# A change to a kernel

A Trainium2 kernel in raw Bass for eight cores. Each change is traced through the code before it is run; then its result is given, and at the end why.

## The inputs

From the reference program:

~~~python
D_MODEL = 1024
BATCH = 16
SEQ = 2048
DEPTH = 1
DEC_BATCH = 32
DEC_SEQ = 32
PAST_LEN = 2048
CHUNK = 64
D_LRU = D_MODEL
N_LRU_HEADS = 16
LRU_BLOCK = D_LRU // N_LRU_HEADS
LRU_C = 8.0
CONV_W = 4
POOL_WINDOWS = (2, 4, 8, 16)
N_POOL_GROUPS = len(POOL_WINDOWS)
D_POOL = D_MODEL // 2
POOL_GROUP = D_POOL // N_POOL_GROUPS
POOL_OUT_GROUP = D_MODEL // N_POOL_GROUPS
POOL_STATE = max(POOL_WINDOWS) - 1
D_PLE = 256
EPS = 1e-6
SPLITS = (D_LRU, 2 * D_LRU, 2 * D_LRU + D_POOL, 2 * D_LRU + D_POOL + D_MODEL,
          2 * D_LRU + D_POOL + 2 * D_MODEL)
IN_COLS = 2 * D_LRU + D_POOL + 3 * D_MODEL
kernel_name = "hybrid_rglru_pool_streaming_step"
def setup_inputs(seed: int = 0) -> dict:
    key = jax.random.key(seed)
    ks = jax.random.split(key, 32)
    f32 = jnp.float32
    nrm = lambda k, shape, s: jax.random.normal(k, shape, f32) * s
    a0 = jax.random.uniform(ks[13], (DEPTH, D_LRU), f32, 0.9, 0.999)
    s = a0 ** (1.0 / LRU_C)
    lru_lambda = jnp.log(s) - jnp.log1p(-s)
    return {
        "x_prompt": nrm(ks[0], (BATCH, SEQ, D_MODEL), 1.0),
        "x_sample": nrm(ks[1], (DEC_BATCH, DEC_SEQ, D_MODEL), 1.0),
        "p_prompt": nrm(ks[2], (DEPTH, BATCH, SEQ, D_PLE), 1.0),
        "p_sample": nrm(ks[3], (DEPTH, DEC_BATCH, DEC_SEQ, D_PLE), 1.0),
        "state_conv": nrm(ks[4], (DEPTH, DEC_BATCH, CONV_W - 1, D_LRU), 1.0),
        "state_lru": nrm(ks[5], (DEPTH, DEC_BATCH, D_LRU), 0.5),
        "state_pool": nrm(ks[6], (DEPTH, DEC_BATCH, POOL_STATE, D_POOL), 1.0),
        "norm_mix": 1.0 + nrm(ks[7], (DEPTH, D_MODEL), 0.05),
        "w_in": nrm(ks[8], (DEPTH, D_MODEL, IN_COLS), D_MODEL ** -0.5),
        "conv_w": nrm(ks[9], (DEPTH, CONV_W, D_LRU), CONV_W ** -0.5),
        "conv_b": nrm(ks[10], (DEPTH, D_LRU), 0.02),
        "w_rg_a": nrm(ks[11], (DEPTH, N_LRU_HEADS, LRU_BLOCK, LRU_BLOCK), LRU_BLOCK ** -0.5),
        "b_rg_a": nrm(ks[12], (DEPTH, D_LRU), 0.02),
        "w_rg_i": nrm(ks[14], (DEPTH, N_LRU_HEADS, LRU_BLOCK, LRU_BLOCK), LRU_BLOCK ** -0.5),
        "b_rg_i": nrm(ks[15], (DEPTH, D_LRU), 0.02),
        "lru_lambda": lru_lambda,
        "w_pool": nrm(ks[16], (DEPTH, N_POOL_GROUPS, POOL_GROUP, POOL_OUT_GROUP), POOL_GROUP ** -0.5),
        "b_pool": nrm(ks[17], (DEPTH, N_POOL_GROUPS, POOL_OUT_GROUP), 0.02),
        "pool_scale": 1.0 + nrm(ks[18], (DEPTH, D_MODEL), 0.1),
        "w_out": nrm(ks[19], (DEPTH, D_MODEL, D_MODEL), D_MODEL ** -0.5),
        "norm_ple": 1.0 + nrm(ks[20], (DEPTH, D_MODEL), 0.05),
        "w_ple_gate": nrm(ks[21], (DEPTH, D_MODEL, D_MODEL), D_MODEL ** -0.5),
        "w_ple": nrm(ks[22], (DEPTH, D_PLE, D_MODEL), D_PLE ** -0.5),
        "final_norm": 1.0 + nrm(ks[23], (D_MODEL,), 0.05),
    }
~~~

## The kernel

This version passes the check below. Parts that the changes do not touch are left out, as marked.

~~~python
import numpy as np
from contextlib import ExitStack
import concourse.bass as bass
import concourse.mybir as mybir
from concourse.bass_utils import run_bass_kernel_spmd
F32 = mybir.dt.float32
BF16 = mybir.dt.bfloat16
AF = mybir.ActivationFunctionType
ALU = mybir.AluOpType
NCORES = 8
EPS = 1e-6
D = 1024
IN_COLS = 5632
NM = IN_COLS // 128
RING_N = 10
NSTAGE = 6
LOOK = 7
SAMPLE = 8
G2, CW, CB, BA, BI, LAM, BP, PSC = 8, 16, 48, 56, 64, 72, 80, 88
HBA, HBI, CL, HCL, BPS = 0, 8, 16, 24, 32
EVEN = dict(halo=-0.5618, xl=0.0, copy=0.0597, save=0.5928, gl=0.1655, conv=0.1166, ml=0.2069, tgl=0.2685,
            tml=0.4572, sml=0.6266, gates=1.2168, tri=1.33, exp=2.321, ti=1.5711, min=2.3304, sqrt=2.5586,
# ... lines 23 to 25 left out
ODD = dict(halo=-0.2559, xl=0.0, copy=0.0412, save=1.1518, gl=0.0998, conv=0.2148, ml=0.2853, tgl=0.1658,
# ... lines 27 to 30 left out
OUT = dict(pb=0.68, o=0.5518, cadd=0.6414, cast=0.8392, csq=1.0673, crs=1.3206, t=1.273, pgm=2.29, th=2.4607,
           f=2.4914, gate=2.5127, res=2.52, ysq=3.0178, yrs=3.1065, fin=3.4123, store=3.7054)
L_STEPS = (("halo", "pool"), ("xl", "pe"), ("copy", "act"), ("save", "pool"), ("gl", "pe"), ("conv", "dve"),
           ("ml", "pe"), ("tgl", "act"), ("tml", "act"), ("sml", "dve"), ("xcb", "act"), ("gates", "pe"),
           ("tri", "act"), ("exp", "act"), ("ti", "dve"), ("min", "dve"), ("a2", "act"), ("sqrt", "act"),
           ("scan", "dve"), ("out", "pool"))
Q1_STEPS = (("xphalo", "pool"), ("xp", "pe"), ("xpcopy", "act"), ("win", "dve"), ("psave", "pool"), ("pl", "dve"))
Q2_STEPS = (("gp", "pe"), ("mp", "pe"), ("tgp", "act"), ("pg", "pe"), ("tmp", "act"), ("smp", "dve"),
            ("spg", "dve"), ("add", "pool"))
ENGINES = ("pe", "act", "dve", "pool", "sp")
TWO_BANKS = ("gates", "o", "pgm", "f", "wp", "sc")
EMPTIES = {("act", "copy"): ("xl",), ("act", "tgl"): ("gl",), ("act", "tml"): ("ml",), ("act", "tri"): ("gates",),
           ("act", "xpcopy"): ("xp",), ("act", "tgp"): ("gp",), ("act", "tmp"): ("mp",), ("dve", "spg"): ("pg",),
           ("dve", "cadd"): ("o",), ("act", "th"): ("pgm",), ("dve", "gate"): ("f",), ("act", "acp"): ("atr",),
           ("act", "stcp"): ("st",), ("dve", "cv"): ("cv",), ("dve", "wp"): ("wp",), ("dve", "sc"): ("sc",)}
W_COL = dict(xl=0, gl=8, ml=28, xp=16, gp=20, mp=36)
def ntiles(S):
    return 1 if S == SAMPLE else 4
A_TILES = [(S, j) for S in range(9) for j in range(ntiles(S))]
A_ORDER = list(range(16)) + [32] + list(range(16, 32))
NAT = len(A_TILES)
def base(S):
    return 20 + 8 * (S - 2)
def l_slot(S, c):
    if S == SAMPLE:
        return base(3 + c // 2) + c
    return 2 * c + S if S < 2 else base(S) + c
def q1_slot(S, g):
    if S == SAMPLE:
        return base(3 + g) + 2 * g + 1
    return 4 * g + S if S < 2 else base(S) + 2 * g + 1
def q2_slot(S, c):
    if S == SAMPLE:
        return base(3 + c // 2) + c + 2
    return 2 * c + 2 + S if S < 2 else base(S) + c + 2
def host(S, c, per=2):
    return 3 + c // per if S == SAMPLE else 0 if S < 2 else S
def plan():
    ev = []
    def at(tau, eng, step, it=0):
        ev.append((tau, len(ev), eng, step, it))
    for S in range(9):
        late = 0.003 if S == SAMPLE else 0.0
        for c in range(8):
            t = l_slot(S, c)
            F = ODD if t % 2 else EVEN
            for step, eng in L_STEPS:
                at(t + F[step] + late, eng, step, (S, c))
            t = q2_slot(S, c)
            F = ODD if t % 2 else EVEN
            for step, eng in Q2_STEPS:
                at(t + F[step] + late, eng, step, (S, c))
        for g in range(4):
            t = q1_slot(S, g)
            F = ODD if t % 2 else EVEN
            for step, eng in Q1_STEPS:
                at(t + F["win" if step == "psave" else step] + late, eng, step, (S, g))
    def a_tile(k, t2, sq, sc):
        i = A_ORDER.index(k)
        at(sq, "act", "asq", k)
# ... lines 91 to 109 left out
    for S in range(3, 8):
        for j, d in enumerate((-6, -4, -2, -1)):
            t2 = base(S) + d
            F = ODD if t2 % 2 else EVEN
# ... lines 114 to 125 left out
        for step, eng in (("pb", "pool"), ("o", "pe"), ("cadd", "dve"), ("cast", "dve"), ("csq", "act"), ("crs", "dve"),
                          ("t", "sp"), ("pgm", "pe"), ("th", "act"), ("f", "pe"), ("gate", "dve"),
                          ("res", "dve" if pi >= 29 else "pool"), ("ysq", "act"), ("yrs", "dve"), ("fin", "dve"),
                          ("store", "sp")):
# ... lines 130 to 134 left out
    for S, t in ((3, base(3) + 10.45), (7, base(7) + 12.0773), (SAMPLE, base(6) + 11.31)):
# ... lines 136 to 160 left out
    for tau, _, eng, step, it in ev:
        if step in W_COL:
# ... lines 163 to 171 left out
    def load(tau):
        nonlocal n_load, seq
        if n_load < NM and n_load < n + NSTAGE:
            at2.append((tau, 10 ** 6 + seq, "sp", "wload", n_load))
            n_load += 1
            seq += 1
# ... lines 178 to 206 left out
        _, _, eng, step, it = what
# ... lines 208 to 219 left out
    order = {e: [] for e in ENGINES}
# ... lines 221 to 226 left out
    for tau, _, eng, step, it in ev:
# ... lines 228 to 236 left out
    return order, fetch, index, last, [k for k, _ in c_order], banks
def c_buf(pi):
    return ("x", pi - 29) if 29 <= pi < 32 else ("r", pi % 3)
def build_program(stop=None):
    nc = bass.Bass("TRN2", target_bir_lowering=False)
    es = ExitStack()
    def din(name, shape, dt=F32):
        return nc.dram_tensor(name, shape, dt, kind="ExternalInput").ap()
    def dout(name, shape):
        return nc.dram_tensor(name, shape, F32, kind="ExternalOutput").ap()
# ... lines 247 to 278 left out
    d_wsc = nc.dram_tensor("win_bf16", [NM, 128, 1024], BF16, kind="Internal").ap()
    def sb(name, shape, dt=F32):
        return es.enter_context(nc.sbuf_tensor(name, shape, dt))[:]
    WOUT = sb("wout", [128, 8 * 1024], BF16)
    WPG = sb("wpg", [128, 8 * 1024], BF16)
    WPE = sb("wpe", [128, 2 * 1024], BF16)
    WA = sb("wa", [128, 8 * 128], BF16)
    WI = sb("wi", [128, 8 * 128], BF16)
    WPOOL = sb("wpool", [128, 4 * 256], BF16)
    G3 = sb("g3bc", [128, 1024])
    G1BC = sb("g1bc", [128, 1024])
    IDF = sb("identf", [128, 128])
    IDB = sb("identb", [128, 128], BF16)
    CV = sb("cvec", [128, 96])
    CV2 = sb("cvec2", [128, 40])
    INVC = sb("invc", [128, 4 * 16])
    NEGH = sb("negh", [128, 1])
    SC16 = sb("sc16", [128, 8 * 16])
    SP60 = sb("sp60", [128, 4 * 60])
    CONVH = [sb("convh%d" % c, [128, 3]) for c in range(8)]
    HST = [sb("hst%d" % c, [128, 1]) for c in range(8)]
    POOLH = [sb("poolh%d" % g, [128, 15]) for g in range(4)]
    STP = sb("stgp", [128, 92])
    STS = sb("stgs", [128, 4 * 92])
    XS = [sb("xs%d" % i, [128, 1024]) for i in range(3)]
    XRT = sb("xrt", [128, 4 * 1024])
    XR = [XRT[:, i * 1024:(i + 1) * 1024] for i in range(3)]
    TGC = XRT[:, 3072:4096]
    UB = [sb("ub%d" % i, [128, 1024], BF16) for i in range(2)]
    U2 = [sb("u2_%d" % i, [128, 1024], BF16) for i in range(2)]
    JUNK = sb("junk", [128, 1024], BF16)
    UT = [sb("ut%d" % i, [128, 8 * 512], BF16) for i in range(2)]
    MG = [sb("mg%d" % i, [128, 8 * 512], BF16) for i in range(2)]
    UTS = sb("uts", [128, 8 * 128], BF16)
    MGS = sb("mgs", [128, 8 * 128], BF16)
    RING = [sb("wr%d" % i, [128, 1024], BF16) for i in range(RING_N)]
    WKT = sb("wk", [128, 14 * 512])
    WKTS = sb("wks", [128, 12 * 128])
    XLW = [sb("xlw%d" % i, [128, 515]) for i in range(2)]
    XPW = sb("xpw", [128, 16 + 527])
    XLWS = sb("xlws", [128, 4 * 35])
    XPWS = sb("xpws", [128, 4 * 63])
    SA = sb("sa", [128, 543])
    SAS = sb("sas", [128, 4 * 63])
    XCB = [sb("xcb%d" % i, [128, 512], BF16) for i in range(2)]
    XCBS = [sb("xcbs%d" % i, [128, 128], BF16) for i in range(2)]
    PL = [sb("pl%d" % i, [128, 512], BF16) for i in range(2)]
    PLS = sb("pls", [128, 128], BF16)
    T16 = sb("t16", [128, 16])
    STA = [sb("sta%d" % i, [128, 4]) for i in range(5)]
    STC = [sb("stc%d" % i, [128, 4]) for i in range(5)]
    U2T = [sb("u2t%d" % i, [128, 8 * 128], BF16) for i in range(2)]
    P32 = [sb("p32_%d" % i, [128, 256]) for i in range(2)]
    PB = [sb("pb%d" % i, [128, 256], BF16) for i in range(2)]
    PT = [sb("pt%d" % i, [128, 256], BF16) for i in range(2)]
    ps_t = es.enter_context(nc.psum_tensor("psum", [128, 8 * 512], F32))
    PS = [ps_t[:, i * 512:(i + 1) * 512] for i in range(8)]
# ... lines 336 to 342 left out
    sc16_v = SC16.rearrange("p (c n) -> p c n", c=8)
    sp60_v = SP60.rearrange("p (g n) -> p g n", g=4)
    wpgf = WPG.bitcast(F32)
    WPGST = [wpgf[:, h * 1024:(h + 1) * 1024] for h in range(4)]
    WST = [WPGST[0], WPGST[1], XR[0], WPGST[2], WPGST[3], XR[1]]
    UST = [XR[2], TGC]
    mg0f = MG[0].bitcast(F32)
    MG0ST = [mg0f[:, h * 1024:(h + 1) * 1024] for h in range(2)]
    def ring(t, width, first, n):
        return [t[:, (first + i) * width:(first + i + 1) * width] for i in range(n)]
    ACC, TR, TI, AA, TM, TG = (ring(WKT, 512, f, n) for f, n in ((0, 2), (2, 2), (4, 2), (6, 2), (10, 3), (13, 1)))
    TG2, TM2 = (ring(WKT, 512, f, 1) for f in (8, 9))
    ACCS, TRS, TIS, AAS, TMS, TGS = (ring(WKTS, 128, f, n)
# ... lines 356 to 359 left out
    VS = TM[1]
    S1 = WKTS[:, 0:1024]
    S2 = UTS.bitcast(F32)
    order, fetch, index, last_use, c_tiles, banks = plan()
    rank = {}
    for eng in ENGINES:
        n = {}
        for step, it in order[eng]:
            n[step] = n.get(step, 0) + 1
            rank[step, it] = n[step]
    def R(step, *it):
        return rank[step, it if len(it) > 1 else it[0]]
    l_list = sorted(((S, c) for S in range(8) for c in range(8)), key=lambda v: l_slot(*v))
    q1_list = sorted(((S, g) for S in range(8) for g in range(4)), key=lambda v: q1_slot(*v))
    q2_list = sorted(((S, c) for S in range(8) for c in range(8)), key=lambda v: q2_slot(*v))
    def back(items, it, n):
        items = [(SAMPLE, i) for i in range(8)] if it[0] == SAMPLE else items
        i = items.index(it) - n
        return items[i] if i >= 0 else None
    def turn(items, it, n):
        return (it[1] if it[0] == SAMPLE else items.index(it)) % n
    names = ("warm g1row ones idf idb spread g1bc vs0 wgz negh xpz "
             "asq ars apow asc atr acp "
             "halo xl copy acc0 save gl conv ml tgl tml sml xcb gates tri exp ti min a2 sqrt mul scan hst out "
             "xphalo xp xpcopy win psave pl gp mp tgp pg tmp smp spg add "
             "pb o cadd cast csq crs cpow pgm th f gate resp resd ysq yrs ypow fin "
             "st stcp stst cv cvd cve cvf iota cvg inv wg wpmm wp scmm sc "
             "vecs wgld wpld scld g3 woutld wpeld wpg wcast_act wcast_dve").split()
    s = {n: es.enter_context(nc.semaphore(n)) for n in names}
    def slots(name, n):
        return [es.enter_context(nc.semaphore("%s%d" % (name, i))) for i in range(n)]
# ... lines 391 to 401 left out
    def xbuf(i):
        return XS[i] if i < 3 else MG0ST[i - 3] if i < 5 else (XR[2], TGC, X7)[i - 5] if i < 8 else XS[(i - 8) % 3]
    def xin(i):
        return (s_x[i], 16) if i < 8 else (s_x[(i - 8) % 3], 16 * (2 + (i - 8) // 3))
    def cbuf(pi):
        kind, b = c_buf(pi)
        return (XR if kind == "r" else XS)[b], (b if kind == "r" else 3 + b)
    c_load, y_store, n_cl = {}, {}, {}
    for step, it in order["sp"]:
        if step == "cload":
            b = cbuf(it)[1]
            n_cl[b] = n_cl.get(b, 0) + 1
            c_load[it] = y_store[it] = 16 * n_cl[b]
    def emptied(step, it, hf):
        if step == "xl":
            return s["acc0"], rank["copy", it]
        if step in ("gates", "o", "pgm", "f"):
            reader = dict(gates="tri", o="cadd", pgm="th", f="gate")[step]
            return s[reader], 2 * rank[reader, it] - 1 + hf
        if step in ("spread", "wp", "sc"):
            return s["g1bc" if step == "spread" else step], hf + 1
        reader = dict(atr="acp", gl="tgl", ml="tml", xp="xpcopy", gp="tgp", mp="tmp", pg="spg", st="stcp", cv="cv")[step]
        return s[reader], rank[reader, it]
    def bank(step, it, hf=0):
        return PS[banks[step, it, hf][0]]
    saved_at = {}
    n_save = [0] * RING_N
    for step, it in order["sp"]:
# ... lines 430 to 432 left out
    def chunk(step, it):
        n = index[host(it[0], it[1], 1 if step == "xp" else 2), W_COL[step] + it[1]]
        if n < NM:
            return n, s["wcast_act" if n % 2 else "wcast_dve"], n // 2 + 1
        r = n % RING_N
        return n, s_ring[r], 16 * ((n - r) // RING_N + 1 - (NM - 1 - r) // RING_N - 1)
    first_user = {}
    for step, it in order["pe"]:
        if step in W_COL:
            first_user.setdefault(chunk(step, it)[0], (step, it))
    def shape(S):
        return (4, 32, 128) if S == SAMPLE else (1, 512, 512)
    def seg(ap, S):
        return ap.rearrange("p (s l) -> p s l", s=shape(S)[0])
    def ut_of(S):
        return (UTS if S == SAMPLE else UT[S % 2]).rearrange("p (k n) -> p k n", k=8)
    def mg_of(S):
        return (MGS if S == SAMPLE else MG[S % 2]).rearrange("p (k n) -> p k n", k=8)
    def xlw_of(it):
        t = XLWS if it[0] == SAMPLE else XLW[l_slot(*it) % 2]
        return t.rearrange("p (s w) -> p s w", s=shape(it[0])[0])
    def xpw_of(S):
        t = XPWS if S == SAMPLE else XPW
        return t, t.rearrange("p (s w) -> p s w", s=shape(S)[0])[:, :, 16:]
    def sa_of(S):
        t = SAS if S == SAMPLE else SA
        return t, t.rearrange("p (s w) -> p s w", s=shape(S)[0])[:, :, 16:]
    def pl_of(it):
        return PLS if it[0] == SAMPLE else PL[turn(q1_list, it, 2)]
    def work(prompt, sample, items, it):
        t = sample if it[0] == SAMPLE else prompt
        return t[turn(items, it, len(t))][:, 0:shape(it[0])[2]]
    def acc_of(it):
        return work(ACC, ACCS, l_list, it)
    def tr_of(it):
        return work(TR, TRS, l_list, it)
    def ti_of(it):
        return work(TI, TIS, l_list, it)
    def aa_of(it):
        return work(AA, AAS, l_list, it)
    def tm_of(it):
        return work(TM, TMS, l_list, it)
    def tg_of(it):
        return work(TG, TGS, l_list, it)
    def xcb_of(it):
        return work(XCB, XCBS, l_list, it)
    def x_src(k):
        S, j = A_TILES[k]
        r = S * 512 + j * 128
        return d_xs[:, :] if S == SAMPLE else d_xp[r:r + 128, :]
    def p_src(k):
        S, j = A_TILES[k]
        r = S * 512 + j * 128
        return d_ps[:, :] if S == SAMPLE else d_pp[r:r + 128, :]
    def y_dst(k):
        S, j = A_TILES[k]
        r = S * 512 + j * 128
        return o_ys[:, :] if S == SAMPLE else o_yp[r:r + 128, :]
    def tg_tail(pi):
        return pi >= 29 and pi % 2 == 1
    def tgc_of(pi):
        return MG0ST[0] if tg_tail(pi) else TGC
    def res_done(pi):
        return (s["resd"], R("res", pi) - R("res", 29) + 1) if pi >= 29 else (s["resp"], R("res", pi))
    def firsts(S):
        return S in (0, 4)
    def lasts(S):
        return S in (3, 7, SAMPLE)
    def pe_program(pe):
        def take(step, it, hf=0):
            b, before = banks[step, it, hf]
            if before:
                pe.wait_ge(*emptied(*before))
            return PS[b]
        def project(step, it):
            S, c = it
            N = shape(S)[2]
            n, sem, val = chunk(step, it)
            b = take(step, it)
            ut_v = ut_of(S)
            wv = RING[n % RING_N].rearrange("p (k n) -> p k n", k=8)
            if first_user[n] == (step, it):
                pe.wait_ge(sem, val)
            for kc in range(8):
                mm = pe.matmul(b[:, 0:N], lhsT=wv[:, kc, :], rhs=ut_v[:, kc, :], start=(kc == 0), stop=(kc == 7))
            mm.then_inc(s[step], 1)
# ... lines 519 to 523 left out
        for step, it in order["pe"]:
# ... lines 525 to 544 left out
            elif step == "gates":
                S, c = it
                N = shape(S)[2]
# ... lines 548 to 553 left out
            elif step == "pg":
                S, c = it
                N = shape(S)[2]
# ... lines 557 to 589 left out
                    mm.then_inc(s["f"], 1)
            elif step == "st":
                S = it
                nseg = shape(S)[0]
                ST = STS if S == SAMPLE else STP
                pe.wait_ge(s["hst"], R("out", S, 7))
                pe.wait_ge(s["save"], R("save", S, 7))
                pe.wait_ge(s["psave"], R("psave", S, 3))
                b = take(step, it)
                for g in range(nseg):
                    mm = pe.transpose(out=b[0:92, g * 128:(g + 1) * 128], in_=ST[:, g * 92:(g + 1) * 92], identity=IDF)
                mm.then_inc(s["st"], 1)
            elif step == "cv":
                pe.wait_ge(s["idf"], 2)
# ... lines 604 to 623 left out
    def act_program(act):
        act.wait_ge(s["negh"], 1)
        act.activation(out=JUNK[:, 0:1], in_=NEGH, func=AF.Square).then_inc(s["warm"], 1)
        junk = s["warm"], 1
        for step, it in order["act"]:
# ... lines 629 to 637 left out
            elif step == "acp":
                S, j = A_TILES[it]
                act.wait_ge(s["atr"], R("atr", it))
                act.activation(out=ut_of(S)[:, :, j * 128:(j + 1) * 128],
                               in_=bank("atr", it).bitcast(BF16).rearrange("p (k n) -> p k n", k=8),
                               func=AF.Copy).then_inc(s["acp"], 1)
            elif step == "wcast":
                n = it
                act.wait_ge(s_wst[n % NSTAGE], 16 * (n // NSTAGE + 1))
                if n >= RING_N:
                    st, who = last_use[fetch[n - RING_N]]
                    act.wait_ge(s[st], rank[st, who])
                    act.wait_ge(s_save[n % RING_N], saved_at[n - RING_N])
                act.activation(out=RING[n % RING_N], in_=WST[n % NSTAGE], func=AF.Copy).then_inc(s["wcast_act"], 1)
            elif step == "copy":
                S, c = it
                nseg, L, N = shape(S)
                b = bank("xl", it)
                act.wait_ge(s["xl"], R("xl", S, c))
                if back(l_list, it, 2 if S != SAMPLE else 1):
                    was = back(l_list, it, 2 if S != SAMPLE else 1)
                    act.wait_ge(s["conv"], 3 * R("conv", *was))
                    act.wait_ge(s["save"], R("save", *was))
                act.activation(out=xlw_of(it)[:, :, 3:3 + L], in_=seg(b[:, 0:N], S), func=AF.Copy).then_inc(s["copy"], 1)
                if back(l_list, it, 2):
                    act.wait_ge(s["ti"], R("ti", *back(l_list, it, 2)))
                elif S == SAMPLE:
                    act.wait_ge(s["sc"], 2)
                else:
                    act.wait_ge(s["wg"], 2)
                act.wait_ge(s["cv"], 1)
                act.activation(out=acc_of(it), in_=b[:, 0:N], func=AF.Identity,
                               scale=CV[:, CW + 24 + c:CW + 25 + c],
                               bias=CV[:, CB + c:CB + c + 1]).then_inc(s["acc0"], 1)
            elif step == "xcb":
                act.wait_ge(s["conv"], 3 * R("conv", *it))
                if back(l_list, it, 2):
                    act.wait_ge(s["gates"], 2 * R("gates", *back(l_list, it, 2)))
                act.activation(out=xcb_of(it), in_=acc_of(it), func=AF.Copy).then_inc(s["xcb"], 1)
            elif step == "tgl":
                S, c = it
                act.wait_ge(s["gl"], R("gl", S, c))
                if back(l_list, it, 1):
                    act.wait_ge(s["sml"], R("sml", *back(l_list, it, 1)))
                if S == SAMPLE and c >= 3:
                    act.wait_ge(s["add"], R("add", S, c - 3))
                act.activation(out=tg_of(it), in_=bank("gl", it)[:, 0:shape(S)[2]], func=AF.Silu).then_inc(s["tgl"], 1)
            elif step == "tml":
                S, c = it
                act.wait_ge(s["ml"], R("ml", S, c))
                if back(l_list, it, 2 if S == SAMPLE else 3):
                    act.wait_ge(s["out"], R("out", *back(l_list, it, 2 if S == SAMPLE else 3)))
                elif S != SAMPLE:
                    act.wait_ge(s["cv"], 1)
                act.activation(out=tm_of(it), in_=bank("ml", it)[:, 0:shape(S)[2]], func=AF.Tanh,
                               scale=0.5).then_inc(s["tml"], 1)
            elif step == "tri":
                S, c = it
                N = shape(S)[2]
                act.wait_ge(s["gates"], 2 * R("gates", S, c) - 1)
                if back(l_list, it, 2):
                    act.wait_ge(s["mul"], R("scan", *back(l_list, it, 2)))
                    act.wait_ge(s["out"], R("out", *back(l_list, it, 2)))
                act.activation(out=tr_of(it), in_=bank("gates", it, 0)[:, 0:N], func=AF.Tanh, scale=0.5,
                               bias=CV2[:, HBA + c:HBA + c + 1]).then_inc(s["tri"], 1)
                act.wait_ge(s["gates"], 2 * R("gates", S, c))
                act.activation(out=ti_of(it), in_=bank("gates", it, 1)[:, 0:N], func=AF.Tanh, scale=0.5,
                               bias=CV2[:, HBI + c:HBI + c + 1]).then_inc(s["tri"], 1)
# ... lines 706 to 784 left out
            elif step == "stcp":
                S = it
                act.wait_ge(s["st"], R("st", S))
                act.wait_ge(s["pl"], R("pl", *{3: (4, 0), 7: (7, 3), SAMPLE: (7, 0)}[S]))
                if R("stcp", S) > 1:
                    act.wait_ge(s["stst"], 16 * states[S])
                n = shape(S)[0] * 128
                act.activation(out=SA[0:92, 0:n], in_=bank("st", S)[0:92, 0:n], func=AF.Copy).then_inc(s["stcp"], 1)
    n_scan = {}
    for step, it in order["dve"]:
        if step == "scan":
            n_scan[it] = (n_scan[last_scan] if n_scan else 0) + shape(it[0])[0]
            last_scan = it
    def scans(S, c):
        return n_scan[S, c]
    states, n = {}, 0
    for step, it in order["sp"]:
        if step == "stst":
            states[it] = n
            n += 3 * shape(it)[0]
    n_states = n
    def dve_program(dve):
        def rstd(st, eps):
            return dve.tensor_scalar(out=st[:, 2:3], in0=st[:, 0:1], scalar1=1.0 / D, scalar2=eps, op0=ALU.mult,
                                     op1=ALU.add)
        dve.wait_ge(s["idf"], 2)
        dve.tensor_copy(out=IDB, in_=IDF).then_inc(s["idb"], 1)
        for hf in range(2):
            dve.wait_ge(s["spread"], hf + 1)
            dve.tensor_copy(out=G1BC[:, hf * 512:(hf + 1) * 512], in_=bank("spread", 0, hf)).then_inc(s["g1bc"], 1)
        for step, it in order["dve"]:
            if step == "ars":
# ... lines 817 to 819 left out
            elif step == "asc":
# ... lines 821 to 827 left out
                dve.scalar_tensor_tensor(out=UB[i % 2], in0=xbuf(i), scalar=STA[i % 5][:, 1:2], in1=G1BC,
                                         op0=ALU.mult, op1=ALU.mult).then_inc(s["asc"], 1)
            elif step == "wcast":
                n = it
                dve.wait_ge(s_wst[n % NSTAGE], 16 * (n // NSTAGE + 1))
                if n >= RING_N:
                    st, who = last_use[fetch[n - RING_N]]
                    dve.wait_ge(s[st], rank[st, who])
                    dve.wait_ge(s_save[n % RING_N], saved_at[n - RING_N])
                dve.tensor_copy(out=RING[n % RING_N], in_=WST[n % NSTAGE]).then_inc(s["wcast_dve"], 1)
            elif step == "conv":
                S, c = it
                nseg, L, N = shape(S)
                xlw_v = xlw_of(it)
                acc_v = seg(acc_of(it), S)
                dve.wait_ge(s["halo"], R("halo", S, c))
                dve.wait_ge(s["acc0"], R("copy", S, c))
                for j in (1, 2, 3):
                    k = 3 - j
                    if j > 1:
                        dve.wait_ge(s["conv"], 3 * R("conv", S, c) - 4 + j)
                    dve.scalar_tensor_tensor(out=acc_v, in0=xlw_v[:, :, 3 - j:3 - j + L],
                                             scalar=CV[:, CW + k * 8 + c:CW + k * 8 + c + 1], in1=acc_v,
                                             op0=ALU.mult, op1=ALU.add).then_inc(s["conv"], 1)
            elif step == "sml":
                dve.wait_ge(s["tgl"], R("tgl", *it))
                dve.wait_ge(s["tml"], R("tml", *it))
                dve.scalar_tensor_tensor(out=tm_of(it), in0=tm_of(it), scalar=1.0, in1=tg_of(it), op0=ALU.add,
                                         op1=ALU.mult).then_inc(s["sml"], 1)
            elif step == "ti":
                dve.wait_ge(s["tri"], 2 * R("tri", *it))
                dve.wait_ge(s["xcb"], R("xcb", *it))
                dve.scalar_tensor_tensor(out=ti_of(it), in0=ti_of(it), scalar=1.0, in1=acc_of(it), op0=ALU.add,
                                         op1=ALU.mult).then_inc(s["ti"], 1)
            elif step == "min":
                dve.wait_ge(s["exp"], R("exp", *it))
                dve.tensor_scalar(out=aa_of(it), in0=aa_of(it), scalar1=1.0 - 2.0 ** -24, scalar2=None,
                                  op0=ALU.min).then_inc(s["min"], 1)
            elif step == "scan":
                S, c = it
                nseg, L, N = shape(S)
                ti, a2, aa = ti_of(it), tr_of(it), aa_of(it)
                dve.wait_ge(s["sqrt"], R("sqrt", S, c))
                dve.wait_ge(s["ti"], R("ti", S, c))
                if firsts(S):
                    dve.memset(a2[:, 0:1], 0.5).then_inc(s["inv"], 1)
                    dve.wait_ge(s["inv"], 6 + len([v for v in order["dve"][:order["dve"].index((step, it)) + 1]
                                                   if v[0] == "scan" and firsts(v[1][0])]))
                dve.tensor_tensor(out=ti, in0=ti, in1=a2, op=ALU.mult).then_inc(s["mul"], 1)
                dve.wait_ge(s["mul"], R("scan", S, c))
                if S != SAMPLE and not firsts(S):
                    dve.wait_ge(s["hst"], R("out", S - 1, c))
                for g in range(nseg):
                    init = 0.0 if firsts(S) else sc16_v[:, c, 12 + g:13 + g] if S == SAMPLE else HST[c]
# ... lines 882 to 884 left out
            elif step == "win":
                S, g = it
                nseg, L, N = shape(S)
                W = 15 + L
# ... lines 889 to 904 left out
            elif step == "pl":
                S, g = it
                nseg, L, N = shape(S)
                W = 15 + L
# ... lines 909 to 988 left out
            elif step == "cv2":
# ... lines 990 to 996 left out
                for g in range(4):
                    dve.tensor_scalar(out=invc_v[:, g, :], in0=invc_v[:, g, :], scalar1=float(2 ** (g + 1)),
                                      scalar2=None, op0=ALU.min).then_inc(s["inv"], 1)
                dve.wait_ge(s["inv"], 5)
                dve.reciprocal(out=INVC, in_=INVC).then_inc(s["inv"], 1)
# ... lines 1002 to 1005 left out
            elif step == "wp":
                for hf in range(2):
                    h = slice(hf * 512, (hf + 1) * 512)
                    dve.wait_ge(s["wpmm"], hf + 1)
                    dve.tensor_tensor(out=WPOOL[:, h], in0=WPA[:, h], in1=bank("wp", 0, hf),
                                      op=ALU.mult).then_inc(s["wp"], 1)
            elif step == "sc":
                dve.wait_ge(s["scmm"], 1)
                dve.tensor_copy(out=SC16, in_=bank("sc", 0, 0)[:, 0:128]).then_inc(s["sc"], 1)
                dve.wait_ge(s["scmm"], 2)
                dve.tensor_copy(out=SP60, in_=bank("sc", 0, 1)[:, 0:240]).then_inc(s["sc"], 1)
            elif step == "wpg":
                u = it
# ... lines 1019 to 1022 left out
                dve.tensor_scalar(out=wpg_v[:, u, :], in0=UST[u % 2], scalar1=CV[:, G2 + u:G2 + u + 1], scalar2=0.5,
                                  op0=ALU.mult, op1=ALU.mult).then_inc(s["wpg"], 1)
    def pool_program(pool):
        def rsqrt(st):
            return pool.tensor_tensor(out=st[:, 1:2], in0=st[:, 2:3], in1=NEGH, op=ALU.pow)
        pool.memset(P32[0][0:1, 0:128], 1.0).then_inc(s["ones"], 1)
        pool.memset(NEGH, -0.5).then_inc(s["negh"], 1)
        pool.memset(XPW[:, 0:16], 0.0).then_inc(s["xpz"], 1)
        pool.memset(XPWS.rearrange("p (s w) -> p s w", s=4)[:, :, 0:16], 0.0).then_inc(s["xpz"], 1)
        pool.memset(IDF, 1.0).then_inc(s["idf"], 1)
        pool.wait_ge(s["idf"], 1)
        pool.affine_select(out=IDF, in_=IDF, pattern=[[-1, 128]], compare_op=ALU.is_equal, fill=0.0, base=0,
                           channel_multiplier=1).then_inc(s["idf"], 1)
# ... lines 1036 to 1039 left out
        for step, it in order["pool"]:
            if step == "apow":
                i = A_ORDER.index(it)
                pool.wait_ge(s["ars"], R("ars", it))
                rsqrt(STA[i % 5]).then_inc(s["apow"], 1)
            elif step == "halo":
                S, c = it
                v = xlw_of(it)
                was = back(l_list, it, 1 if S == SAMPLE else 2)
                if was:
                    pool.wait_ge(s["conv"], 3 * R("conv", *was))
                if firsts(S):
                    pool.memset(v[:, :, 0:3], 0.0).then_inc(s["halo"], 1)
                elif S == SAMPLE:
                    pool.wait_ge(s["sc"], 1)
                    pool.tensor_copy(out=v[:, :, 0:3],
                                     in_=sc16_v[:, c, 0:12].rearrange("p (s r) -> p s r", r=3)).then_inc(s["halo"], 1)
                else:
                    pool.wait_ge(s["save"], R("save", S - 1, c))
                    pool.tensor_copy(out=v[:, :, 0:3], in_=CONVH[c].unsqueeze(1)).then_inc(s["halo"], 1)
            elif step == "save":
                S, c = it
                nseg, L, N = shape(S)
                v = xlw_of(it)
                pool.wait_ge(s["copy"], R("copy", S, c))
                if lasts(S):
                    if S == 7:
                        pool.wait_ge(s["st"], R("st", 3))
                    stv = (STS if S == SAMPLE else STP).rearrange("p (s n) -> p s n", s=nseg)
                    pool.tensor_copy(out=stv[:, :, 0:24].rearrange("p s (r c) -> p s r c", c=8)[:, :, :, c],
                                     in_=v[:, :, L:L + 3]).then_inc(s["save"], 1)
                else:
                    pool.wait_ge(s["halo"], R("halo", S, c))
                    pool.tensor_copy(out=CONVH[c].unsqueeze(1), in_=v[:, :, L:L + 3]).then_inc(s["save"], 1)
            elif step == "out":
                S, c = it
                nseg, L, N = shape(S)
                ti = ti_of(it)
                pool.wait_ge(s["scan"], scans(S, c))
                if lasts(S):
                    if S == 7:
                        pool.wait_ge(s["st"], R("st", 3))
                    stv = (STS if S == SAMPLE else STP).rearrange("p (s n) -> p s n", s=nseg)
                    pool.tensor_copy(out=stv[:, :, 84 + c:85 + c], in_=seg(ti, S)[:, :, L - 1:L]).then_inc(s["hst"], 1)
                else:
                    pool.tensor_copy(out=HST[c], in_=ti[:, N - 1:N]).then_inc(s["hst"], 1)
                pool.wait_ge(s["sml"], R("sml", S, c))
                if S == 0:
                    pool.wait_ge(s["asc"], R("asc", A_ORDER[3 + c // 4]))
                elif 2 <= S < SAMPLE and c == 0:
                    pool.wait_ge(s["o"], 2 * R("o", c_tiles.index(4 * (S - 2) + 3)))
                pool.tensor_tensor(out=mg_of(S)[:, c, :], in0=ti, in1=tm_of(it), op=ALU.mult).then_inc(s["out"], 1)
            elif step == "xphalo":
                S, g = it
                v = xpw_of(S)[1]
                was = back(q1_list, it, 1)
                if was:
                    pool.wait_ge(s["pl"], R("pl", *was))
                if firsts(S):
                    pool.memset(v[:, :, 0:15], 0.0).then_inc(s["xphalo"], 1)
                elif S == SAMPLE:
                    pool.wait_ge(s["sc"], 2)
                    pool.tensor_copy(out=v[:, :, 0:15],
                                     in_=sp60_v[:, g, :].rearrange("p (s r) -> p s r", r=15)).then_inc(s["xphalo"], 1)
# ... lines 1104 to 1150 left out
    def sp_program(sp):
# ... lines 1152 to 1154 left out
        for step, it in order["sp"]:
# ... lines 1156 to 1226 left out
            elif step == "stst":
                S = it
# ... lines 1229 to 1277 left out
    def _(e):
        sp_program(e)
    @block.tensor
    def _(e):
        pe_program(e)
    @block.scalar
    def _(e):
        act_program(e)
    @block.vector
    def _(e):
        dve_program(e)
    @block.gpsimd
    def _(e):
        pool_program(e)
    es.close()
    return nc
_CACHE = {}
def _get_program():
    if "nc" not in _CACHE:
        _CACHE["nc"] = build_program()
    return _CACHE["nc"]
def kernel(x_prompt, x_sample, p_prompt, p_sample, state_conv, state_lru, state_pool,
# ... lines 1300 to 1324 left out
    R = res.results
# ... lines 1326 to 1333 left out
    return tuple(np.ascontiguousarray(a.astype(np.float32)) for a in (y_prompt, y_sample, ncp, nlp, npp, ncs, nls, nps))
~~~

## The check

Each version is built for the chip and then run in the instruction-level simulator with its race detector on. The run must end, and the outputs must be finite and agree with the reference within bounds. A version can fail by a data race, a semaphore race, a deadlock, NaN or inf, wrong values, a read of memory that it has not written, or a refusal by the build. The simulator fills memory that was never written with NaN and refuses most reads of bytes that still belong to an earlier tile.

## Change 1, to the kernel above

~~~diff
--- before.py
+++ after.py
@@ -39,7 +39,7 @@
             ("spg", "dve"), ("add", "pool"))
 ENGINES = ("pe", "act", "dve", "pool", "sp")
 TWO_BANKS = ("gates", "o", "pgm", "f", "wp", "sc")
-EMPTIES = {("act", "copy"): ("xl",), ("act", "tgl"): ("gl",), ("act", "tml"): ("ml",), ("act", "tri"): ("gates",),
+EMPTIES = {("dve", "conv"): ("xl",), ("act", "tgl"): ("gl",), ("act", "tml"): ("ml",), ("act", "tri"): ("gates",),
            ("act", "xpcopy"): ("xp",), ("act", "tgp"): ("gp",), ("act", "tmp"): ("mp",), ("dve", "spg"): ("pg",),
            ("dve", "cadd"): ("o",), ("act", "th"): ("pgm",), ("dve", "gate"): ("f",), ("act", "acp"): ("atr",),
            ("act", "stcp"): ("st",), ("dve", "cv"): ("cv",), ("dve", "wp"): ("wp",), ("dve", "sc"): ("sc",)}
@@ -63,6 +63,10 @@
     if S == SAMPLE:
         return base(3 + c // 2) + c + 2
     return 2 * c + 2 + S if S < 2 else base(S) + c + 2
+def firsts(S):
+    return S in (0, 4)
+def lasts(S):
+    return S in (3, 7, SAMPLE)
 def host(S, c, per=2):
     return 3 + c // per if S == SAMPLE else 0 if S < 2 else S
 def plan():
@@ -75,7 +79,8 @@
             t = l_slot(S, c)
             F = ODD if t % 2 else EVEN
             for step, eng in L_STEPS:
-                at(t + F[step] + late, eng, step, (S, c))
+                if S == SAMPLE or step != "halo" and (step != "save" or not lasts(S)):
+                    at(t + F[step] + late, eng, step, (S, c))
             t = q2_slot(S, c)
             F = ODD if t % 2 else EVEN
             for step, eng in Q2_STEPS:
@@ -314,7 +319,8 @@
     RING = [sb("wr%d" % i, [128, 1024], BF16) for i in range(RING_N)]
     WKT = sb("wk", [128, 14 * 512])
     WKTS = sb("wks", [128, 12 * 128])
-    XLW = [sb("xlw%d" % i, [128, 515]) for i in range(2)]
+    HW = sb("hw", [128, 9])
+    HC = [sb("hc%d" % c, [128, 3]) for c in range(8)]
     XPW = sb("xpw", [128, 16 + 527])
     XLWS = sb("xlws", [128, 4 * 35])
     XPWS = sb("xpws", [128, 4 * 63])
@@ -380,7 +386,7 @@
         return (it[1] if it[0] == SAMPLE else items.index(it)) % n
     names = ("warm g1row ones idf idb spread g1bc vs0 wgz negh xpz "
              "asq ars apow asc atr acp "
-             "halo xl copy acc0 save gl conv ml tgl tml sml xcb gates tri exp ti min a2 sqrt mul scan hst out "
+             "hwz halo xl copy acc0 tail hc save gl conv ml tgl tml sml xcb gates tri exp ti min a2 sqrt mul scan hst out "
              "xphalo xp xpcopy win psave pl gp mp tgp pg tmp smp spg add "
              "pb o cadd cast csq crs cpow pgm th f gate resp resd ysq yrs ypow fin "
              "st stcp stst cv cvd cve cvf iota cvg inv wg wpmm wp scmm sc "
@@ -414,7 +420,7 @@
             c_load[it] = y_store[it] = 16 * n_cl[b]
     def emptied(step, it, hf):
         if step == "xl":
-            return s["acc0"], rank["copy", it]
+            return s["conv"], convs(*it)
         if step in ("gates", "o", "pgm", "f"):
             reader = dict(gates="tri", o="cadd", pgm="th", f="gate")[step]
             return s[reader], 2 * rank[reader, it] - 1 + hf
@@ -440,6 +446,9 @@
     for step, it in order["pe"]:
         if step in W_COL:
             first_user.setdefault(chunk(step, it)[0], (step, it))
+    tails = {it: i + 1 for i, it in enumerate(it for st, it in order["act"] if st == "copy" and it[0] != SAMPLE)}
+    hcs = {it: i for i, it in enumerate(it for st, it in order["pool"] if st == "save" and it[0] != SAMPLE)}
+    n_prompt_copy = {c: rank["copy", (SAMPLE, c)] - c - 1 for c in range(8)}
     def shape(S):
         return (4, 32, 128) if S == SAMPLE else (1, 512, 512)
     def seg(ap, S):
@@ -448,9 +457,7 @@
         return (UTS if S == SAMPLE else UT[S % 2]).rearrange("p (k n) -> p k n", k=8)
     def mg_of(S):
         return (MGS if S == SAMPLE else MG[S % 2]).rearrange("p (k n) -> p k n", k=8)
-    def xlw_of(it):
-        t = XLWS if it[0] == SAMPLE else XLW[l_slot(*it) % 2]
-        return t.rearrange("p (s w) -> p s w", s=shape(it[0])[0])
+    xlws_v = XLWS.rearrange("p (s w) -> p s w", s=4)
     def xpw_of(S):
         t = XPWS if S == SAMPLE else XPW
         return t, t.rearrange("p (s w) -> p s w", s=shape(S)[0])[:, :, 16:]
@@ -494,10 +501,6 @@
         return MG0ST[0] if tg_tail(pi) else TGC
     def res_done(pi):
         return (s["resd"], R("res", pi) - R("res", 29) + 1) if pi >= 29 else (s["resp"], R("res", pi))
-    def firsts(S):
-        return S in (0, 4)
-    def lasts(S):
-        return S in (3, 7, SAMPLE)
     def pe_program(pe):
         def take(step, it, hf=0):
             b, before = banks[step, it, hf]
@@ -593,7 +596,10 @@
                 nseg = shape(S)[0]
                 ST = STS if S == SAMPLE else STP
                 pe.wait_ge(s["hst"], R("out", S, 7))
-                pe.wait_ge(s["save"], R("save", S, 7))
+                if S == SAMPLE:
+                    pe.wait_ge(s["save"], R("save", S, 7))
+                else:
+                    pe.wait_ge(s["tail"], tails[S, 7])
                 pe.wait_ge(s["psave"], R("psave", S, 3))
                 b = take(step, it)
                 for g in range(nseg):
@@ -654,11 +660,11 @@
                 nseg, L, N = shape(S)
                 b = bank("xl", it)
                 act.wait_ge(s["xl"], R("xl", S, c))
-                if back(l_list, it, 2 if S != SAMPLE else 1):
-                    was = back(l_list, it, 2 if S != SAMPLE else 1)
-                    act.wait_ge(s["conv"], 3 * R("conv", *was))
-                    act.wait_ge(s["save"], R("save", *was))
-                act.activation(out=xlw_of(it)[:, :, 3:3 + L], in_=seg(b[:, 0:N], S), func=AF.Copy).then_inc(s["copy"], 1)
+                if S == SAMPLE:
+                    if c:
+                        act.wait_ge(s["conv"], convs(S, c - 1))
+                        act.wait_ge(s["save"], R("save", S, c - 1))
+                    act.activation(out=xlws_v[:, :, 3:3 + L], in_=seg(b[:, 0:N], S), func=AF.Copy).then_inc(s["copy"], 1)
                 if back(l_list, it, 2):
                     act.wait_ge(s["ti"], R("ti", *back(l_list, it, 2)))
                 elif S == SAMPLE:
@@ -669,8 +675,17 @@
                 act.activation(out=acc_of(it), in_=b[:, 0:N], func=AF.Identity,
                                scale=CV[:, CW + 24 + c:CW + 25 + c],
                                bias=CV[:, CB + c:CB + c + 1]).then_inc(s["acc0"], 1)
+                if S != SAMPLE and not lasts(S):
+                    if not firsts(S):
+                        act.wait_ge(s["save"], R("save", S - 1, c))
+                    act.activation(out=CONVH[c], in_=b[:, N - 3:N], func=AF.Copy).then_inc(s["tail"], 1)
+                elif S != SAMPLE:
+                    if S == 7:
+                        act.wait_ge(s["st"], R("st", 3))
+                    act.activation(out=STP[:, 0:24].rearrange("p (r c) -> p r c", c=8)[:, :, c], in_=b[:, N - 3:N],
+                                   func=AF.Copy).then_inc(s["tail"], 1)
             elif step == "xcb":
-                act.wait_ge(s["conv"], 3 * R("conv", *it))
+                act.wait_ge(s["conv"], convs(*it))
                 if back(l_list, it, 2):
                     act.wait_ge(s["gates"], 2 * R("gates", *back(l_list, it, 2)))
                 act.activation(out=xcb_of(it), in_=acc_of(it), func=AF.Copy).then_inc(s["xcb"], 1)
@@ -797,6 +812,13 @@
             last_scan = it
     def scans(S, c):
         return n_scan[S, c]
+    n_conv, n = {}, 0
+    for step, it in order["dve"]:
+        if step == "conv":
+            n += 3 if it[0] == SAMPLE or firsts(it[0]) else 4
+            n_conv[it] = n
+    def convs(S, c):
+        return n_conv[S, c]
     states, n = {}, 0
     for step, it in order["sp"]:
         if step == "stst":
@@ -838,17 +860,26 @@
             elif step == "conv":
                 S, c = it
                 nseg, L, N = shape(S)
-                xlw_v = xlw_of(it)
-                acc_v = seg(acc_of(it), S)
-                dve.wait_ge(s["halo"], R("halo", S, c))
+                acc = acc_of(it)
+                n = convs(S, c) - (3 if S == SAMPLE or firsts(S) else 4)
                 dve.wait_ge(s["acc0"], R("copy", S, c))
+                if S == SAMPLE:
+                    dve.wait_ge(s["halo"], R("halo", S, c))
+                elif not firsts(S):
+                    dve.wait_ge(s["save"], R("save", S - 1, c))
+                    dve.tensor_tensor(out=acc[:, 0:3], in0=acc[:, 0:3], in1=HC[c], op=ALU.add).then_inc(s["conv"], 1)
+                    n += 1
                 for j in (1, 2, 3):
-                    k = 3 - j
-                    if j > 1:
-                        dve.wait_ge(s["conv"], 3 * R("conv", S, c) - 4 + j)
-                    dve.scalar_tensor_tensor(out=acc_v, in0=xlw_v[:, :, 3 - j:3 - j + L],
-                                             scalar=CV[:, CW + k * 8 + c:CW + k * 8 + c + 1], in1=acc_v,
-                                             op0=ALU.mult, op1=ALU.add).then_inc(s["conv"], 1)
+                    w = CV[:, CW + (3 - j) * 8 + c:CW + (3 - j) * 8 + c + 1]
+                    if j > 1 or S != SAMPLE and not firsts(S):
+                        dve.wait_ge(s["conv"], n)
+                    if S == SAMPLE:
+                        dve.scalar_tensor_tensor(out=seg(acc, S), in0=xlws_v[:, :, 3 - j:3 - j + L], scalar=w,
+                                                 in1=seg(acc, S), op0=ALU.mult, op1=ALU.add).then_inc(s["conv"], 1)
+                    else:
+                        dve.scalar_tensor_tensor(out=acc[:, j:N], in0=bank("xl", it)[:, 0:N - j], scalar=w,
+                                                 in1=acc[:, j:N], op0=ALU.mult, op1=ALU.add).then_inc(s["conv"], 1)
+                    n += 1
             elif step == "sml":
                 dve.wait_ge(s["tgl"], R("tgl", *it))
                 dve.wait_ge(s["tml"], R("tml", *it))
@@ -1026,6 +1057,7 @@
         def rsqrt(st):
             return pool.tensor_tensor(out=st[:, 1:2], in0=st[:, 2:3], in1=NEGH, op=ALU.pow)
         pool.memset(P32[0][0:1, 0:128], 1.0).then_inc(s["ones"], 1)
+        pool.memset(HW, 0.0).then_inc(s["hwz"], 1)
         pool.memset(NEGH, -0.5).then_inc(s["negh"], 1)
         pool.memset(XPW[:, 0:16], 0.0).then_inc(s["xpz"], 1)
         pool.memset(XPWS.rearrange("p (s w) -> p s w", s=4)[:, :, 0:16], 0.0).then_inc(s["xpz"], 1)
@@ -1044,33 +1076,36 @@
                 rsqrt(STA[i % 5]).then_inc(s["apow"], 1)
             elif step == "halo":
                 S, c = it
-                v = xlw_of(it)
-                was = back(l_list, it, 1 if S == SAMPLE else 2)
-                if was:
-                    pool.wait_ge(s["conv"], 3 * R("conv", *was))
-                if firsts(S):
-                    pool.memset(v[:, :, 0:3], 0.0).then_inc(s["halo"], 1)
-                elif S == SAMPLE:
-                    pool.wait_ge(s["sc"], 1)
-                    pool.tensor_copy(out=v[:, :, 0:3],
-                                     in_=sc16_v[:, c, 0:12].rearrange("p (s r) -> p s r", r=3)).then_inc(s["halo"], 1)
+                if c:
+                    pool.wait_ge(s["conv"], convs(S, c - 1))
+                pool.wait_ge(s["sc"], 1)
+                pool.tensor_copy(out=xlws_v[:, :, 0:3],
+                                 in_=sc16_v[:, c, 0:12].rearrange("p (s r) -> p s r", r=3)).then_inc(s["halo"], 1)
+            elif step == "save" and it[0] == SAMPLE:
+                S, c = it
+                pool.wait_ge(s["copy"], R("copy", S, c) - n_prompt_copy[c])
+                stv = STS.rearrange("p (s n) -> p s n", s=4)
+                pool.tensor_copy(out=stv[:, :, 0:24].rearrange("p s (r c) -> p s r c", c=8)[:, :, :, c],
+                                 in_=xlws_v[:, :, 32:35]).then_inc(s["save"], 1)
+            elif step == "save":
+                S, c = it
+                h, hc = CONVH[c], HC[c]
+                pool.wait_ge(s["tail"], tails[S, c])
+                pool.wait_ge(s["conv"], convs(S, c))
+                if hcs[S, c]:
+                    pool.wait_ge(s["save"], R("save", S, c) - 1)
                 else:
-                    pool.wait_ge(s["save"], R("save", S - 1, c))
-                    pool.tensor_copy(out=v[:, :, 0:3], in_=CONVH[c].unsqueeze(1)).then_inc(s["halo"], 1)
-            elif step == "save":
-                S, c = it
-                nseg, L, N = shape(S)
-                v = xlw_of(it)
-                pool.wait_ge(s["copy"], R("copy", S, c))
-                if lasts(S):
-                    if S == 7:
-                        pool.wait_ge(s["st"], R("st", 3))
-                    stv = (STS if S == SAMPLE else STP).rearrange("p (s n) -> p s n", s=nseg)
-                    pool.tensor_copy(out=stv[:, :, 0:24].rearrange("p s (r c) -> p s r c", c=8)[:, :, :, c],
-                                     in_=v[:, :, L:L + 3]).then_inc(s["save"], 1)
-                else:
-                    pool.wait_ge(s["halo"], R("halo", S, c))
-                    pool.tensor_copy(out=CONVH[c].unsqueeze(1), in_=v[:, :, L:L + 3]).then_inc(s["save"], 1)
+                    pool.wait_ge(s["hwz"], 1)
+                w = CV[:, CW:CW + 24].rearrange("p (k c) -> p k c", c=8)[:, :, c]
+                pool.tensor_tensor(out=HW[:, 0:3], in0=h, in1=w[:, 0:1].broadcast_to([128, 3]),
+                                   op=ALU.mult).then_inc(s["hc"], 1)
+                pool.tensor_tensor(out=HW[:, 3:5], in0=h[:, 1:3], in1=w[:, 1:2].broadcast_to([128, 2]),
+                                   op=ALU.mult).then_inc(s["hc"], 1)
+                pool.tensor_tensor(out=HW[:, 6:7], in0=h[:, 2:3], in1=w[:, 2:3], op=ALU.mult).then_inc(s["hc"], 1)
+                pool.wait_ge(s["hc"], 4 * hcs[S, c] + 3)
+                pool.tensor_tensor(out=hc, in0=HW[:, 0:3], in1=HW[:, 3:6], op=ALU.add).then_inc(s["hc"], 1)
+                pool.wait_ge(s["hc"], 4 * hcs[S, c] + 4)
+                pool.tensor_tensor(out=hc, in0=hc, in1=HW[:, 6:9], op=ALU.add).then_inc(s["save"], 1)
             elif step == "out":
                 S, c = it
                 nseg, L, N = shape(S)
~~~

### Trace

1. The hunks in order.
 - `EMPTIES`: ("dve","conv") frees the xl bank in the plan, instead of ("act","copy").
 - `firsts`/`lasts` move to module level.
 - `plan`: "halo" remains for SAMPLE only; "save" goes for S = 3 and 7.
 - Buffers: two XLW go; HW [128,9] and eight HC [128,3] arrive.
 - Semaphores: hwz, tail, hc are added.
 - `emptied("xl")` returns `s["conv"], convs(*it)`.
 - Tables `tails`, `hcs`, `n_prompt_copy`, and `n_conv`.
 - PE "st" waits tail for a prompt.
 - ACT "copy": prompt drops its copy to XLW, keeps acc0, and adds a tail read `b[:, N - 3:N]` into CONVH or STP.
 - ACT "xcb": count becomes `convs`.
 - DVE "conv": prompt reads the PSUM bank; an HC add comes first when S is not 0 or 4.
 - Pool: HW memset, sample halo and save, and a prompt save that computes HC.

2. Is the halo arithmetic right? CONVH holds h = (x[-3], x[-2], x[-1]). `HW[:, 0:3]` = h·w0, `HW[:, 3:5]` = h[1:3]·w1, `HW[:, 6:7]` = h[2]·w2. The sum at column 0 is x[-3]w0 + x[-2]w1 + x[-1]w2, at column 1 x[-2]w0 + x[-1]w1, at column 2 x[-1]w0. The taps j = 1, 2, 3 add in[0:N-j] to acc[j:N] with weight row 3-j, so all four taps are present. HW columns 5, 7 and 8 are read without being multiplied into; `pool.memset(HW, 0.0)` with `hwz` covers them.

3. Are the new counts right? `convs`: 3 for S = 0, 4 and SAMPLE, 4 otherwise. For a firsts tile n starts at total-3; j=1 has no wait, j=2 waits total-2, j=3 total-1. For others, the add is total-4, and j=1 waits total-3. These match one increment per instruction. `hc`: 3 products and one add per save, so `4 * hcs + 3` and `+ 4` hold for save 0 (3, 4) and save 1 (7, 8). The last add increments save, and the next save waits `R("save", S, c) - 1` before rewriting HW.

4. Sample copy counts: only sample copies now raise `copy`. `R("copy") - n_prompt_copy[c]` = c + 1. Sample slots are base(3+c//2)+c, rising with c, so c + 1 is the right value. Sample halo waits `convs(S, c - 1)` before it overwrites XLWS; the sample copy waits that and save. Sample bank freeing by conv is sound, because conv waits acc0, which follows the copy on ACT.

5. CONVH and HC ownership. tail(S,c) waits save(S-1,c), whose Pool products read CONVH, when S is 1, 2, 5 or 6. For S = 4 there is no wait, yet conv(3,c) waited save(2,c) and ACT's xcb(3,c) waited conv(3,c), eight slots earlier. HC[c] is rewritten by save(S,c) only after `convs(S, c)`. conv(1,0) reads HC[0] after save(0,0). CV on Pool: the tail comes after ACT's `act.wait_ge(s["cv"], 1)`. These orders are closed.

6. Deadlock? Slot of (0,c) is 2c, of (1,c) 2c+1. tail(1,c) at about 2c+1.04 waits save(0,c) at 2c+0.593, which waits conv(0,c) at 2c+0.117 and tail(0,c) at 2c+0.06. tail(7,c) waits st(3), planned at 28+10.45 = 38.45, against slot 60. No cycle shows in the printed lines.

7. STP: tail(3,c) writes columns r·8+c, and PE "st" waits `tails[3, 7]`, a running ACT count that covers c = 0..7. Tail counts are one per prompt copy, so the number agrees.

8. Operands: a VectorE tap has one PSUM input, the bank, with SBUF acc and a pointer scalar. ACT reads three fp32 PSUM columns into SBUF. All are legal. SBUF shrinks by about 4 KiB.

9. Who reads the xl bank of prompt tile (0,0)? ACT acc0 over [0,512), ACT tail over [509,512), DVE taps over [0,511), [0,510), [0,509). DVE waits `dve.wait_ge(s["acc0"], R("copy", S, c))` only. The tail is the next ACT instruction after acc0, at S = 0 with no wait between. So when acc0 = 1, DVE's first tap and ACT's tail both become startable. Does anything keep them apart? DVE never waits `tail`; ACT does not wait conv until xcb. The Trainium skill's PSUM page says that two different engines on one bank and quadrant at once collide, ScalarE read with VectorE read included, even at disjoint columns. Here both use the same bank and all four quadrants. Nothing orders them.

10. Who may overwrite the bank? The next taker executes `pe.wait_ge(*emptied(*before))`, now conv reaching `convs(0,0)` = 3. conv's own predecessors are acc0 and DVE instructions, none of which imply the tail. For S = 1 the tail also has `act.wait_ge(s["save"], R("save", S - 1, c))`, but conv waits for the same save. So a PE write into that bank against the tail's read is not ordered by the take itself.

11. Could PE know the tail by another path? ACT is strict FIFO, so a PE wait on a later ACT result, such as a bank freed by tgl or tml, would carry it. In the EVEN slot copy is at 0.0597, conv frees at 0.1166 and tgl only follows at 0.2685. In that window ACT offers PE no event from this tile after the tail. xcb comes later, with gates at 1.2168. A slot takes some nine or ten banks of eight, so the bank comes back within a slot. The bank assignment is partly left out, so whether every reuse is covered cannot be established; the printed wait alone does not cover it.

12. The old code had no such hole: Pool save read XLW, and the only bank readers were ACT's copy and acc0, the second being what `emptied` named. The new third reader, the tail, has a waiter only in Pool save and in "st".

13. Weighing: the arithmetic, counts and buffer hand-overs close. The tail read is the fault. From prompt tile (0,0) it shares a PSUM bank with DVE's taps with no order between, and the PE overwrite waits only for the taps. The forecast is a race on the xl bank, met before any wrong value would be compared. A pass would need the detector to tolerate read beside read and every bank reuse to be covered by a later ACT wait.

Verdict before the run: it fails with a data race (chance of passing: 21 in 100).

### Result

The version failed with a data race.

~~~text
PsumBankConflict: PSUM bank conflict (core 0): DVE READ(psum) and the earlier Activation READ(psum) both use PSUM bank 1, partitions 0-31, and nothing orders them: the earlier instruction is Activation instruction #19 and engine DVE is only synchronized with Activation instructions through #18.
Prior Instruction I-7773 : ACT Activation out=[dt.float32@convh0_set:[[3, 128], [1, 3]]] in=[dt.float32@psum_set+1021:[[4096, 128], [1, 3]], 0, 1, 0] func=ActivationFunctionType.Copy  update:S[tail]++1
Current Instruction I-11087 : DVE TensorScalarPtr out=[dt.float32@wk_set+1:[[7168, 128], [1, 511]]] in=[dt.float32@psum_set+512:[[4096, 128], [1, 511]], dt.float32@cvec_set+32:[[96, 128], [1, 1]], dt.float32@wk_set+1:[[7168, 128], [1, 511]]] op0=AluOpType.mult reverse0=False op1=AluOpType.add reverse1=False apply_transpose=False is_tensor_scalar_addr=False is_scalar_tensor_tensor=True is_tensor_tensor_scan=False negate_second_output=False  update:S[conv]++1
~~~

## Trying a fix

Step 9 found this fault: Activation instruction #19 is the tail copy into `CONVH[0]` from `psum_set+1021`, and the DVE tap on bank 1 knows Activation only through #18, `acc0`. The taps need `tails[S, c]`; that also closes the overwrite in step 10.

~~~diff
--- before.py
+++ after.py
@@ -864,4 +864,6 @@
                 n = convs(S, c) - (3 if S == SAMPLE or firsts(S) else 4)
                 dve.wait_ge(s["acc0"], R("copy", S, c))
+                if S != SAMPLE:
+                    dve.wait_ge(s["tail"], tails[S, c])
                 if S == SAMPLE:
                     dve.wait_ge(s["halo"], R("halo", S, c))
~~~

Each prompt tap now follows the tail read of its bank, and PE, waiting for `conv`, follows both. `tails` counts one increment per prompt copy, so the value is exact. The new edge makes `conv` of S = 7 depend on `st` of S = 3, planned over twenty slots earlier, so a cycle is unlikely. The main risk is a hidden second fault in the HC hand-over or in left-out lines; the printed waits appear to close it. Chance of passing: 85 in 100.

The patched version passed the check.

The run confirms that the wait for `tails[S, c]` closes the reported race and that no second fault shows; the patched version was not run on a chip. The patch cures the fault, and `emptied` gains the tail through `conv`. It gives up the overlap of tail and taps, which the bank forbids, and also that of the tail with the HC add, which reads no PSUM. For prompt tiles the kept `acc0` wait is now redundant.

## Why change 1 failed

The deciding rule is the message's, and the Trainium skill's PSUM page agrees: a ScalarE read and a VectorE read of one bank and quadrant collide even at disjoint columns, raising an error and mostly returning wrong data. Before the change both bank readers were on ACT and `conv` read XLW in SBUF. A chip would be harmed whenever the two reads overlap (not run).

The trace in hindsight. Step 9 decided it: the right bank readers, the right missing wait, and tile (0, 0) as the likely first place.

Step 11 is false in "A slot takes some nine or ten banks of eight". A steady prompt slot uses xl, gl, ml and two gates (5), gp, mp and pg (3), xp at half (0.5), and four output tiles of six banks per eight slots (3): 11.5, before any sample tile is counted. Slot 0 has no Q2 step or output tile, but how many banks the input tiles and the setup take there is not printed.

Steps 10 and 11 left PE's overwrite open, with the bank assignment partly left out. The first result reports only read beside read, so it does not settle that doubt for the failing version. The patched version does not have that hole.

To carry over. When a change gives a PSUM bank a reader on a second engine, check that each pair of readers on different engines that touch the same 32-partition quadrant of it is ordered, reads included, and that the wait covers the last earlier reader, not just the one before it.
